# A change to a kernel

A Trainium2 kernel in Tile for eight cores. Each change is traced through the code before it is run; then its result is given, and at the end why.

## The inputs

From the reference program:

~~~python
D_MODEL = 1024
BATCH = 1
SEQ = 2048
DEPTH = 1
D_MIX = 2 * D_MODEL
D_ATT = D_MIX // 2
ATT_HEAD_DIM = 64
ATT_HEADS = D_ATT // ATT_HEAD_DIM
ATT_STEPS = 128
DILATIONS = (1, 4, 16)
D_SSM = D_MIX - D_ATT
SSM_HEAD_DIM = 64
SSM_HEADS = D_SSM // SSM_HEAD_DIM
SSM_GROUPS = 2
SSM_STATE = 128
CONV_WIDTH = 4
CHUNK = 128
D_CONV = D_SSM + 2 * SSM_GROUPS * SSM_STATE
D_IN_PROJ = 4 * D_ATT + D_SSM + D_CONV + SSM_HEADS
SPLITS = (D_ATT, 2 * D_ATT, 3 * D_ATT, 4 * D_ATT, 4 * D_ATT + D_SSM, 4 * D_ATT + D_SSM + D_CONV)
NORM_EPS = 1e-5
kernel_name = 'hybrid_dilated_attn_ssd_block'
_drawn_inputs = setup_float32
def setup_float32(seed: int = 0) -> dict:
    key = jax.random.key(0)
    ks = jax.random.split(key, 14)
    beta = (8.0 * DEPTH) ** -0.25
    f32 = jnp.float32
    x = jax.random.normal(ks[0], (BATCH, SEQ, D_MODEL), f32)
    col_scale = np.ones((D_IN_PROJ,), np.float32)
    col_scale[2 * D_ATT:3 * D_ATT] = beta
    col_scale[4 * D_ATT + D_SSM:4 * D_ATT + 2 * D_SSM] = beta
    w_in = jax.random.normal(ks[1], (DEPTH, D_MODEL, D_IN_PROJ), f32) * (D_MODEL ** -0.5) * jnp.asarray(col_scale)
    conv_w = jax.random.normal(ks[2], (DEPTH, CONV_WIDTH, D_CONV), f32) * (CONV_WIDTH ** -0.5)
    conv_b = 0.02 * jax.random.normal(ks[3], (DEPTH, D_CONV), f32)
    dt0 = jnp.exp(jax.random.uniform(ks[4], (DEPTH, SSM_HEADS), f32, math.log(1e-3), math.log(1e-1)))
    dt_bias = dt0 + jnp.log(-jnp.expm1(-dt0))
    a_log = jnp.log(jax.random.uniform(ks[5], (DEPTH, SSM_HEADS), f32, 1.0, 16.0))
    d_skip = 1.0 + 0.1 * jax.random.normal(ks[6], (DEPTH, SSM_HEADS), f32)
    att_norm_g = 1.0 + 0.1 * jax.random.normal(ks[7], (DEPTH, D_ATT), f32)
    ssm_norm_g = 1.0 + 0.1 * jax.random.normal(ks[8], (DEPTH, D_SSM), f32)
    w_out = jax.random.normal(ks[9], (DEPTH, D_MIX, D_MODEL), f32) * (D_MIX ** -0.5) * beta
    ln_g = 1.0 + 0.1 * jax.random.normal(ks[10], (DEPTH, D_MODEL), f32)
    ln_b = 0.02 * jax.random.normal(ks[11], (DEPTH, D_MODEL), f32)
    return {'x': x, 'w_in': w_in, 'conv_w': conv_w, 'conv_b': conv_b, 'dt_bias': dt_bias,
            'a_log': a_log, 'd_skip': d_skip, 'att_norm_g': att_norm_g, 'ssm_norm_g': ssm_norm_g,
            'w_out': w_out, 'ln_g': ln_g, 'ln_b': ln_b}
def setup_float32(seed=0):
    import zlib
    import numpy as np
    out = dict(_drawn_inputs(seed))
    spreads = {}
    factors = {'conv_b': 3.806, 'ln_b': 2.849, 'd_skip': 2.683}
    for name, (base, spread) in spreads.items():
        noise = np.random.default_rng([zlib.crc32(name.encode()), seed]).standard_normal(out[name].shape)
        drawn = base * np.exp(spread * noise) if base else spread * noise
        out[name] = __import__('jax').numpy.asarray(drawn.astype(out[name].dtype))
    for name, factor in factors.items():
        out[name] = (out[name] * factor).astype(out[name].dtype)
    return out
def setup_inputs():
    return {k: jnp.asarray(v).astype(jnp.bfloat16) for k, v in setup_float32(0).items()}
~~~

## The kernel

This version passes the check below.

~~~python
import numpy as np
import ml_dtypes
import concourse.bass as bass
from concourse import mybir
from concourse.libnrt import ArmIdentity, get_dma_mask_from_physical
BF = mybir.dt.bfloat16
F32 = mybir.dt.float32
ACTF = mybir.ActivationFunctionType
OP = mybir.AluOpType
DIL = (1, 4, 16)
ALPHA = 2.0 ** 0.25
EPS = 1e-5
NPBF = ml_dtypes.bfloat16
GS = {1: 32, 4: 10, 16: 4}
NG = {1: 4, 4: 13, 16: 32}
G0 = {1: 13, 4: 17, 16: 30}
def input_shard_spec():
    return {}
def _split3(v):
    v = np.asarray(v, np.float32)
    hi = v.astype(NPBF).astype(np.float32)
    mid = (v - hi).astype(NPBF).astype(np.float32)
    lo = (v - hi - mid).astype(NPBF).astype(np.float32)
    return hi, mid, lo
def _tables():
    p = np.arange(128)
    ident = np.eye(128)
    tri = (p[:, None] <= p[None, :]).astype(np.float32)
    ones = np.ones((128, 128))
    consts = np.concatenate([ident, tri, tri * 0.25, ones], axis=1).astype(NPBF)
    q = np.arange(2048)
    jl = {1: q % 128, 4: (q % 512) // 4, 16: q // 16}
    pat = np.zeros((64, 2048), np.float32)
    pat[1:4] = 1.0
    for di, d in enumerate(DIL):
        pat[4 + 3 * di:7 + 3 * di] = jl[d] - 64
        for g in range(NG[d]):
            pat[G0[d] + g] = (jl[d] // GS[d] == g)
    pat = pat.astype(NPBF)
    k = np.arange(256)[None, :]
    steps = p[:, None] + 128 - k
    base = np.where((steps >= 0) & (steps <= 128), -steps, -1e30).astype(np.float32)
    i64 = (p % 64)[:, None]
    k16 = np.arange(128)[None, :]
    b16 = []
    for H in range(2):
        stp = 64 * H + i64 - k16[:, :64 * (H + 1)]
        b16.append(np.where(stp >= 0, -stp, -1e30).astype(np.float32))
    base = np.concatenate([base] + b16, axis=1)
    aug = np.zeros((8, 128, 5, 128), np.float32)
    scol = np.zeros((8, 128, 6), np.float32)
    for c in range(8):
        for hh in range(2):
            slope = np.float32(2.0 ** (-8.0 * (2 * c + hh + 1) / 16))
            for v, (d, nxt) in enumerate(((1, 0), (1, 1), (4, 0), (4, 1), (16, 0))):
                s = np.float32(slope * d)
                r0 = 64 * hh
                aug[c, r0, v, :] = -1.0
                di = DIL.index(d)
                for i, t in enumerate(_split3(s * (p - 64 - 128 * nxt).astype(np.float32))):
                    aug[c, r0 + 1 + i, v, :] = t
                for i, t in enumerate(_split3(-s)):
                    aug[c, r0 + 4 + 3 * di + i, v, :] = t
                for g in range(NG[d]):
                    bad = (p // GS[d] < g) if nxt else (p // GS[d] > g)
                    aug[c, r0 + G0[d] + g, v, :] = np.where(bad, -1e30, 0.0)
            for di, d in enumerate(DIL):
                scol[c, :, hh * 3 + di] = slope * d
    same = (p[:, None] % 64 == p[None, :] % 64)
    pair = np.concatenate([0.5 * same, np.where(p[:, None] == p[None, :], 0.5, -0.5) * same], axis=1).astype(np.float32)
    return consts, pat, base, pair, aug.reshape(8, 128, 640).astype(NPBF), scol
def kernel(tc, ins, outs):
    nc = tc.nc
    x, w_in, w_out, out = ins["x"], ins["w_in"], ins["w_out"], outs[0]
    consts_np, pat_np, base_np, pair_np, aug_np, scol_np = _tables()
    t_const = nc.inline_tensor(consts_np, name="t_const")
    t_pat = nc.inline_tensor(pat_np, name="t_pat")
    t_base = nc.inline_tensor(base_np, name="t_base")
    t_pair = nc.inline_tensor(pair_np, name="t_pair")
    t_aug = nc.inline_tensor(aug_np, name="t_aug")
    t_scol = nc.inline_tensor(scol_np, name="t_scol")
    pid = nc.partition_id()
    GROUPS = [list(range(8))]
    by_logical = {ArmIdentity(i, n=128).logical: ArmIdentity(i, n=128) for i in range(128)}
    from contextlib import ExitStack
    with ExitStack() as st:
        cp = st.enter_context(tc.sbuf_pool(name="cp", bufs=1))
        ps = st.enter_context(tc.psum_pool(name="ps", bufs=6))
        pj = st.enter_context(tc.psum_pool(name="pj", bufs=2))
        wk = st.enter_context(tc.sbuf_pool(name="wk", bufs=2))
        early = ExitStack()
        ep = early.enter_context(tc.sbuf_pool(name="ep", bufs=1))
        def bank(dt=F32, shape=(128, 512)):
            return ps.tile(list(shape), dt, tag="ps", name="psb")
        def pbank():
            return pj.tile([128, 512], F32, tag="pj", name="pjb")
        HS = (slice(0, 64), slice(64, 128))
        S512 = lambda c: slice(c * 512, (c + 1) * 512)
        wo = cp.tile([128, 16, 1024], BF, name="wo")
        xT = [wo[:, 4 * c:4 * c + 4, :].rearrange("p a (b f) -> p (a b) f", b=2) for c in range(4)]
        offs = {"q": pid * 128, "k": pid * 128 + 1024, "v": pid * 128 + 2048,
                "xs": pid * 128 + 5120, "za": pid * 128 + 3072, "zs": pid * 128 + 4096}
        wt = {n: ep.tile([128, 8, 128], BF, name=f"w_{n}") for n in offs}
        wbc = ep.tile([128, 8, 64], BF, name="wbc")
        wdt = ep.tile([128, 8, 32], BF, name="wdt")
        def load_w(n, eng=None):
            (eng or nc.scalar).dma_start(out=wt[n][:], in_=w_in[0, :, bass.ds(offs[n], 128)].rearrange("(k p) c -> p k c", p=128))
        def load_x(c, eng=None, k0=0, k1=8):
            (eng or nc.sync).dma_start_transpose(out=xT[c][:, k0:k1, :], in_=x[0, c * 512:(c + 1) * 512, k0 * 128:k1 * 128])
        nc.vector.memset(wdt[:], 0.0)
        load_x(0)
        load_w("q")
        load_w("k")
        load_x(1)
        load_w("v")
        load_w("xs", nc.sync)
        bcoff = (pid & 4) * 32 + (pid & 1) * 64 + (pid & 2) * 128
        nc.sync.dma_start(out=wbc[:], in_=w_in[0, :, bass.ds(bcoff + 6144, 64)].rearrange("(k p) c -> p k c", p=128))
        nc.sync.dma_start(out=wdt[:, :, 0:2], in_=w_in[0, :, bass.ds(pid * 2 + 6656, 2)].rearrange("(k p) c -> p k c", p=128))
        zero = ep.tile([128, 512], BF, name="zero")
        nc.vector.memset(zero[:], 0.0)
        def warm(n, src):
            p = bank()
            for _ in range(n):
                nc.tensor.matmul(p[:], src[:, 0:128], src[:], start=True, stop=True)
        warm(25, zero)
        base = ep.tile([128, 448], F32, name="base")
        sm = cp.tile([128, 3, 2], BF, name="sm")
        scol = cp.tile([128, 6], F32, name="scol")
        nc.gpsimd.dma_start(out=scol[:], in_=t_scol[bass.ds(pid, 1), :, :].rearrange("a p f -> p (a f)"))
        nc.gpsimd.dma_start(out=base[:], in_=t_base[:])
        for i, n in enumerate(("dt_bias", "a_log", "d_skip")):
            nc.gpsimd.dma_start(out=sm[:, i, :], in_=ins[n][0:1, bass.ds(pid * 2, 2)].to_broadcast([128, 2]))
        consts = cp.tile([128, 512], BF, name="consts")
        nc.gpsimd.dma_start(out=consts[:], in_=t_const[:])
        ident, tri, gmask, ones = (consts[:, i * 128:(i + 1) * 128] for i in range(4))
        prm = cp.tile([32, 128], BF, name="prm")
        nc.vector.memset(prm[:], 0.0)
        prmb = ep.tile([1, 128], BF, name="prmb")
        cw, cb = ins["conv_w"], ins["conv_b"]
        def load_prm():
            for i, (o, n, at) in enumerate(((pid * 128, 128, 0), (bcoff + 1024, 64, 0), (bcoff + 1024, 64, 64))):
                row = 0 if i == 0 else 4
                nc.gpsimd.dma_start(out=prm[row:row + 4, at:at + n], in_=cw[0, :, bass.ds(o, n)])
                dst = prm[8:9] if i == 0 else prmb
                nc.gpsimd.dma_start(out=dst[:, at:at + n], in_=cb[:, bass.ds(o, n)])
            nc.gpsimd.dma_start(out=prm[10:18, :], in_=ins["att_norm_g"].rearrange("o (k p) -> (o k) p", p=128))
            nc.gpsimd.dma_start(out=prm[18:26, :], in_=ins["ssm_norm_g"].rearrange("o (k p) -> (o k) p", p=128))
        augL = cp.tile([128, 5, 128], BF, name="augL")
        qa = cp.tile([128, 2, 2048], BF, name="qa")
        qT, AUG = qa[:, 0, :], qa[:, 1, :]
        def late_loads():
            load_x(2); load_x(3)
            load_w("za", nc.sync); load_w("zs", nc.sync)
            nc.sync.dma_start(out=augL[:], in_=t_aug[bass.ds(pid, 1), :, :].rearrange("a p (v f) -> p (a v) f", v=5))
            nc.sync.dma_start(out=AUG[0:64, :], in_=t_pat[:])
            nc.sync.dma_start(out=AUG[64:128, :], in_=t_pat[:])
        late_loads()
        MK = {0: (0, 256), 1: (256, 512), (2, 0): (512, 576), (2, 1): (576, 704)}
        masks = ep.tile([128, 2, 704], F32, name="masks")
        for di, (a, b, o) in enumerate(((0, 256, 0), (0, 256, 256), (256, 448, 512))):
            for hh in range(2):
                nc.vector.tensor_scalar(masks[:, hh, o:o + b - a], base[:, a:b], scol[:, hh * 3 + di:hh * 3 + di + 1], None, OP.mult)
        load_prm()
        Vd = [cp.tile([128, 16, 3, 64], BF, name=f"V{d}") for d in DIL]
        nc.gpsimd.memset(Vd[0][:, :, 1:2, :], 1.0)
        vx = [nc.dram_tensor(f"vx{H}", [1024, 192], BF) for H in range(2)]
        prmT = cp.tile([128, 32], F32, name="prmT")
        dg = ep.tile([128, 4, 128], BF, name="dg")
        dcol = cp.tile([128, 1], F32, name="dcol")
        acol = cp.tile([128, 2], F32, name="acol")
        bl2 = cp.tile([128, 8], F32, name="bl2")
        nc.vector.memset(bl2[:, 0:1], float(np.log(0.25)))
        nc.vector.memset(bl2[:, 1:2], -0.5)
        nc.vector.memset(bl2[:, 2:8], 0.0)
        nc.vector.memset(bl2[:, 5:6], EPS / ALPHA ** 2)
        def params():
            pp = bank(BF, (128, 32))
            nc.tensor.transpose(pp[:], prm[:], ident[0:32, 0:32])
            nc.vector.tensor_copy(prmT[:], pp[:])
            for k in range(4):
                nc.vector.tensor_scalar(dg[:, k, :], ident, prmT[:, 4 + k:5 + k], None, OP.mult)
        def params2():
            nc.vector.tensor_scalar(dcol[0:64], sm[0:64, 2, 0:1], 0.5, None, OP.mult)
            nc.vector.tensor_scalar(dcol[64:128], sm[64:128, 2, 1:2], 0.5, None, OP.mult)
            nc.scalar.activation(acol[:], sm[:, 1, :], ACTF.Exp)
            nc.vector.tensor_scalar(acol[:], acol[:], -1.0, None, OP.mult)
        def proj(n, c):
            p = pbank()
            w = wt[n]
            for k in range(8):
                nc.tensor.matmul(p[:], w[:, k, :], xT[c][:, k, :], start=(k == 0), stop=(k == 7))
            return p
        big = cp.tile([128, 4, 2048], BF, name="big")
        kT, xsT, BT, CT = (big[:, i, :] for i in range(4))
        m = [cp.tile([128, 16, 2], BF, name=f"m{d}") for d in DIL]
        qk16 = cp.tile([128, 2, 16, 128], BF, name="qk16")
        q16, k16 = qk16[:, 0, :, :], qk16[:, 1, :, :]
        q4 = lambda t, n, r: t[:, n * 512 + r: (n + 1) * 512: 4]
        def ttr(dst, src, msk):
            jk = ep.tile([128, 256], BF, tag="junk", name="junk", bufs=2)
            n = src.shape[-1]
            nc.vector.tensor_tensor_reduce(jk[:, 0:n], src, msk, 1.0, -3e38, OP.add, OP.max, dst)
        def q_proj(c):
            p = proj("q", c)
            nc.scalar.mul(qT[:, S512(c)], p[:], 0.125)
            nc.gpsimd.tensor_copy(q16[:, :, c * 32:(c + 1) * 32], qT[:, S512(c)].rearrange("p (j r) -> p r j", r=16))
        def k_proj(c):
            p = proj("k", c)
            nc.scalar.copy(kT[:, S512(c)], p[:])
            nc.gpsimd.tensor_copy(k16[:, :, c * 32:(c + 1) * 32], kT[:, S512(c)].rearrange("p (j r) -> p r j", r=16))
        def v_proj(c):
            p = pbank()
            for i in range(4):
                for k in range(8):
                    nc.tensor.matmul(p[:, i * 128:(i + 1) * 128], xT[c][:, k, i * 128:(i + 1) * 128], wt["v"][:, k, :], start=(k == 0), stop=(k == 7))
            nc.scalar.copy(Vd[0][:, 4 * c:4 * c + 4, 0::2, :], p[:].rearrange("p (t h e) -> p t h e", t=4, h=2))
            if c % 2:
                H = c // 2
                flat = lambda t: t.rearrange("p t a e -> p t (a e)")
                nc.sync.dma_start(out=vx[H][:].rearrange("(b p) f -> p b f", p=128), in_=flat(Vd[0][:, 8 * H:8 * H + 8]))
                for n in range(2):
                    nc.sync.dma_start(out=flat(Vd[1][:, 8 * H + 4 * n:8 * H + 4 * n + 4]), in_=vx[H][512 * n:512 * n + 512, :].rearrange("(j r) f -> j r f", r=4))
                nc.sync.dma_start(out=flat(Vd[2][64 * H:64 * H + 64]), in_=vx[H][:].rearrange("(j r) f -> j r f", r=16))
        def pass1_d1(c, half):
            if True:
                S = [bank(), bank()]
                for b2 in range(2):
                    b = 4 * c + 2 * half + b2
                    lo = 128 if b == 0 else 0
                    for hh in range(2):
                        nc.tensor.matmul(S[hh][:, b2 * 256 + lo:(b2 + 1) * 256], qT[HS[hh], b * 128:(b + 1) * 128],
                                         kT[HS[hh], b * 128 - 128 + lo:(b + 1) * 128], start=True, stop=True)
                for b2 in range(2):
                    b = 4 * c + 2 * half + b2
                    lo = 128 if b == 0 else 0
                    for hh in range(2):
                        ttr(m[0][:, b, hh:hh + 1], S[hh][:, b2 * 256 + lo:(b2 + 1) * 256], masks[:, hh, lo:256])
        def pass1_d4(c, half):
            if True:
                S = [bank(), bank()]
                lo = 128 if c == 0 else 0
                for b2 in range(2):
                    r = 2 * half + b2
                    for hh in range(2):
                        if c > 0:
                            nc.tensor.matmul(S[hh][:, b2 * 256:b2 * 256 + 128], q4(qT, c, r)[HS[hh]], q4(kT, c - 1, r)[HS[hh]], start=True, stop=True)
                        nc.tensor.matmul(S[hh][:, b2 * 256 + 128:b2 * 256 + 256], q4(qT, c, r)[HS[hh]], q4(kT, c, r)[HS[hh]], start=True, stop=True)
                for b2 in range(2):
                    r = 2 * half + b2
                    for hh in range(2):
                        ttr(m[1][:, 4 * c + r, hh:hh + 1], S[hh][:, b2 * 256 + lo:(b2 + 1) * 256], masks[:, hh, 256 + lo:512])
        def pass1_d16(H, gs):
            nk = 64 * (H + 1)
            per = 512 // nk
            a, b = MK[(2, H)]
            for g in gs:
                S = [bank(), bank()]
                for i in range(per):
                    for rr in range(2):
                        r = 2 * (g * per + i) + rr
                        for hh in range(2):
                            nc.tensor.matmul(S[hh][64 * rr:64 * rr + 64, i * nk:(i + 1) * nk], q16[HS[hh], r, 64 * H:64 * H + 64], k16[HS[hh], r, 0:nk],
                                             start=True, stop=True)
                for i in range(per):
                    for hh in range(2):
                        ttr(m[2][:, 8 * H + g * per + i, hh:hh + 1], S[hh][:, i * nk:(i + 1) * nk], masks[:, hh, a:b])
        raw = ep.tile([128, 2051], BF, name="rawxs")
        nc.gpsimd.memset(raw[:, 0:3], 0.0)
        rbc = [ep.tile([128, 515], BF, name=f"rbc{H}") for H in range(2)]
        nc.gpsimd.memset(rbc[0][0:64, 0:3], 0.0)
        dtr = ep.tile([128, 2, 512], BF, name="dtr")
        bcx = [nc.dram_tensor(f"bcx{H}", [1024, 512], BF) for H in range(2)]
        zT = {n: cp.tile([128, 2048], BF, name=f"z{n}") for n in ("za", "zs")}
        def bc_proj(H):
            p = pbank()
            for k in range(8):
                for i in range(2):
                    nc.tensor.matmul(p[HS[i], :], wbc[:, k, :], xT[2 * H + i][:, k, :], start=(k == 0), stop=(k == 7), skip_group_check=True)
            nc.scalar.copy(rbc[H][:, 3:515], p[:])
            nc.scalar.copy(rbc[H][64:128, 0:3], p[0:64, 509:512])
            if H == 0:
                nc.scalar.copy(rbc[1][0:64, 0:3], p[64:128, 509:512])
        def dt_proj():
            p = pbank()
            for k in range(8):
                for c in range(4):
                    nc.tensor.matmul(p[32 * c:32 * c + 32, :], wdt[:, k, :], xT[c][:, k, :], start=(k == 0), stop=(k == 7), skip_group_check=True)
            nc.scalar.copy(dtr[:, 0, :], p[:])
            nc.vector.tensor_tensor(dtr[:, 1, :], p[:], dtr[:, 0, :], OP.subtract)
        def conv(src, o, wrow, brow, dst):
            if wrow == 0:
                wv = lambda k: prmT[:, k:k + 1]
                a = ep.tile([128, 512], F32, tag="conv", name="conv", bufs=2)
                nc.scalar.activation(a[:], src[:, o:o + 512], ACTF.Identity, bias=prmT[:, brow:brow + 1], scale=wv(0))
                for k in range(1, 4):
                    nc.vector.scalar_tensor_tensor(a[:], src[:, o + k:o + k + 512], wv(k), a[:], OP.mult, OP.add)
            else:
                a = bank()
                for k in range(4):
                    nc.tensor.matmul(a[:], dg[:, k, :], src[:, o + k:o + k + 512], start=(k == 0), stop=False)
                nc.tensor.matmul(a[:], prmb[:], ones[0:1, 0:1].to_broadcast([1, 512]), start=False, stop=True)
            t = wk.tile([128, 512], BF, tag="tanh", name="tanh")
            nc.scalar.activation(t[:], a[:], ACTF.Tanh, scale=0.5)
            nc.vector.scalar_tensor_tensor(dst, t[:], 1.0, a[:], OP.add, OP.mult)
        def exchange(H):
            sb = wk.tile([128, 512], BF, tag="sbc", name="sbc")
            conv(rbc[H], 0, 4, 9, sb[:])
            with tc.collective(replica_groups=GROUPS, shared_outs=[bcx[H][:]], sems=1) as cc:
                (recv,) = cc.sems
                cc.remote_dma_broadcast_einops(bcx[H][:], sb[:], remote_sem=recv, repeat="R p f -> S (R p) f")
                cc.wait_inc(recv, 16, acquire=[bcx[H][:]])
            for t, T in enumerate((BT, CT)):
                for i in range(2):
                    nc.gpsimd.dma_start(out=T[64 * i:64 * i + 64, H * 1024:(H + 1) * 1024].rearrange("p (t f) -> p t f", t=2),
                                      in_=bcx[H][bass.ds((pid & 4) * 128 + (2 * t + i) * 128, 128), :].rearrange("(t p) f -> p t f", t=2))
        def xs_proj(c):
            p = proj("xs", c)
            nc.scalar.copy(raw[:, 3 + c * 512:3 + (c + 1) * 512], p[:])
            conv(raw, c * 512, 0, 8, xsT[:, S512(c)])
        def gate(n, c):
            p = proj(n, c)
            t = wk.tile([128, 512], BF, tag="tanh", name="tanh")
            nc.scalar.activation(t[:], p[:], ACTF.Tanh, scale=0.5)
            nc.vector.scalar_tensor_tensor(zT[n][:, S512(c)], t[:], 1.0, p[:], OP.add, OP.mult)
        sv = {}
        cl = lambda n, d=F32: cp.tile([128, 32], d, name=n)
        c3 = lambda t: t.rearrange("p (c h) -> p c h", h=2)
        def dt_a():
            pd = bank(F32, (128, 32))
            for i in range(4):
                for j in range(2):
                    nc.tensor.matmul(pd[:].rearrange("p (c i h) -> p i c h", c=4, i=4)[:, i], dtr[:, j, i * 128:(i + 1) * 128],
                                     ident.rearrange("p (c f) -> p c f", f=32)[:, :, 0:2], start=(j == 0), stop=(j == 1))
            d0 = cl("d0")
            nc.vector.tensor_tensor(c3(d0[:]), c3(pd[:]), sm[:, 0:1, :].to_broadcast([128, 16, 2]), OP.add)
            ab = cl("ab")
            nc.scalar.activation(ab[:], d0[:], ACTF.Abs)
            nc.scalar.activation(ab[:], ab[:], ACTF.Exp, scale=-1.0)
            nc.scalar.activation(ab[:], ab[:], ACTF.Ln, bias=1.0)
            dt = cl("dt")
            nc.vector.scalar_tensor_tensor(dt[:], d0[:], 0.0, ab[:], OP.max, OP.add)
            hdt = cl("hdt")
            nc.vector.tensor_scalar(hdt[:], dt[:], 0.5, None, OP.mult)
            adt = cl("adt")
            nc.vector.tensor_tensor(c3(adt[:]), c3(dt[:]), acol[:].unsqueeze(1).to_broadcast([128, 16, 2]), OP.mult)
            ahi, alo = cl("ahi", BF), cl("alo", BF)
            nc.vector.tensor_copy(ahi[:], adt[:])
            nc.vector.tensor_tensor(alo[:], adt[:], ahi[:], OP.subtract)
            sv.update(hdt=hdt, ahi=ahi, alo=alo)
        def dt_b():
            ahi, alo = sv["ahi"], sv["alo"]
            pc = bank(F32, (128, 32))
            nc.tensor.matmul(pc[:], tri, ahi[:], start=True, stop=False)
            nc.tensor.matmul(pc[:], tri, alo[:], start=False, stop=True)
            pt = bank(F32, (128, 32))
            nc.tensor.matmul(pt[:], ones, ahi[:], start=True, stop=False)
            nc.tensor.matmul(pt[:], ones, alo[:], start=False, stop=True)
            cs, ncs, d2e, dec = cl("cs"), cl("ncs"), cl("d2e"), cl("dec")
            nc.vector.tensor_copy(cs[:], pc[:])
            nc.vector.tensor_scalar(ncs[:], cs[:], -1.0, None, OP.mult)
            nc.vector.tensor_tensor(d2e[:], pt[:], cs[:], OP.subtract)
            nc.scalar.activation(dec[:], pt[:], ACTF.Exp)
            nc.scalar.activation(d2e[:], d2e[:], ACTF.Exp)
            sv.update(cs=cs, ncs=ncs, d2e=d2e, dec=dec)
        def mrep(c):
            H, jo = c // 2, (c % 2) * 32
            R = [bank() for _ in range(3)]
            for hh in range(2):
                h = HS[hh]
                col = lambda t, idx: t[:, idx, hh:hh + 1].to_broadcast([128, 64])
                for i in range(4):
                    nc.tensor.matmul(R[0][h, i * 128:(i + 1) * 128], col(m[0], 4 * c + i), ident[:], start=True, stop=True)
                    nc.tensor.matmul(R[1][h, i::4], col(m[1], 4 * c + i), ident[:], start=True, stop=True)
                for r in range(16):
                    o = (r % 2) * 64 + jo
                    nc.tensor.matmul(R[2][h, r::16], col(m[2], 8 * H + r // 2), ident[:, o:o + 32], start=True, stop=True)
            t = wk.tile([128, 2, 512], BF, tag="mr", name="mr")
            nc.scalar.copy(t[:, 0, :], R[0][:])
            nc.scalar.copy(t[:, 1, :], R[2][:])
            nc.vector.tensor_tensor(t[:, 0, :], t[:, 0, :], R[1][:], OP.max)
            for lo in (0, 64):
                h = slice(lo, lo + 1)
                nc.vector.tensor_tensor(AUG[h, S512(c)], t[h, 0, :], t[h, 1, :], OP.max)
        def pt_tiles(c, v):
            i0 = 1 if (v == 1 and c == 0) else 0
            res = []
            S = [bank(), bank()]
            for hh in range(2):
                h = HS[hh]
                if v < 2:
                    rhs = AUG[h, c * 512 + i0 * 128:(c + 1) * 512]
                else:
                    rhs = AUG[h, S512(c)].rearrange("p (j r) -> p r j", r=4)
                nc.tensor.matmul(S[hh][:, i0 * 128:], augL[h, v, :], rhs, start=True, stop=False, skip_group_check=True)
            for i in range(i0, 4):
                for hh in range(2):
                    h = HS[hh]
                    if v < 2:
                        kb = 4 * c + i - v
                        l, r = kT[h, kb * 128:(kb + 1) * 128], qT[h, (4 * c + i) * 128:(4 * c + i + 1) * 128]
                    else:
                        l, r = q4(kT, c - (v - 2), i)[h], q4(qT, c, i)[h]
                    nc.tensor.matmul(S[hh][:, i * 128:(i + 1) * 128], l, r, start=False, stop=(i == 3), skip_group_check=True)
            for hh in range(2):
                P = wk.tile([128, 4, 128], BF, tag="P", name="P", bufs=12)
                pf = P[:].rearrange("p t q -> p (t q)")
                nc.scalar.activation(pf[:, i0 * 128:], S[hh][:, i0 * 128:], ACTF.Exp)
                sgn = 1 if v % 2 == 0 else -1
                nc.gpsimd.affine_select(P[:, i0:, :], P[:, i0:, :], [[0, 4 - i0], [sgn, 128]], OP.is_ge, 0.0, base=0, channel_multiplier=-sgn)
                res.append(P)
            return res
        def pt16(H):
            nk = 64 * (H + 1)
            res = []
            for g in range(2):
                S = [bank(), bank()]
                for hh in range(2):
                    h = HS[hh]
                    rhs = AUG[h, H * 1024:(H + 1) * 1024].rearrange("p (j r) -> p r j", r=16)[:, g * 8:(g + 1) * 8, :]
                    nc.tensor.matmul(S[hh][0:nk, :], augL[h, 4, 0:nk], rhs, start=True, stop=False, skip_group_check=True)
                for i in range(8):
                    r = g * 8 + i
                    for hh in range(2):
                        h = HS[hh]
                        nc.tensor.matmul(S[hh][0:nk, i * 64:(i + 1) * 64], k16[h, r, 0:nk], q16[h, r, H * 64:(H + 1) * 64],
                                         start=False, stop=(i == 7), skip_group_check=True)
                for hh in range(2):
                    P = wk.tile([128, 8, 64], BF, tag="P16", name="P16", bufs=4)
                    nc.scalar.activation(P[0:nk].rearrange("p t q -> p (t q)"), S[hh][0:nk, :], ACTF.Exp)
                    nc.gpsimd.affine_select(P[0:nk], P[0:nk], [[0, 8], [1, 64]], OP.is_ge, 0.0, base=64 * H, channel_multiplier=-1)
                    res.append(P)
            return res
        attT, ssmT = zT["za"], zT["zs"]
        at = {}
        def att_p(c, v):
            at.setdefault(c, {})[v] = pt_tiles(c, v)
        def att_p16(H):
            at[("p16", H)] = pt16(H)
        def att_pv(c):
            H = c // 2
            nk = 64 * (H + 1)
            tiles, P16 = at[c], at[("p16", H)]
            O = [bank(), bank()]
            vsl = lambda di, t, hh: Vd[di][:, t, hh:hh + 2, :]
            for hh in range(2):
                first = True
                for i in range(4):
                    nc.tensor.matmul(O[hh][:, i * 128:(i + 1) * 128], vsl(0, 4 * c + i, hh), tiles[0][hh][:, i, :], start=first, stop=False, skip_group_check=True)
                    first = False
                for i in range(4):
                    if 4 * c + i > 0:
                        nc.tensor.matmul(O[hh][:, i * 128:(i + 1) * 128], vsl(0, 4 * c + i - 1, hh), tiles[1][hh][:, i, :], start=False, stop=False, skip_group_check=True)
                for i in range(4):
                    nc.tensor.matmul(O[hh][:, i::4], vsl(1, 4 * c + i, hh), tiles[2][hh][:, i, :], start=False, stop=False, skip_group_check=True)
                    if c > 0:
                        nc.tensor.matmul(O[hh][:, i::4], vsl(1, 4 * c - 4 + i, hh), tiles[3][hh][:, i, :], start=False, stop=False, skip_group_check=True)
                for r in range(16):
                    P = P16[(r // 8) * 2 + hh]
                    jo = (c % 2) * 32
                    nc.tensor.matmul(O[hh][:, r::16], Vd[2][0:nk, r, hh:hh + 2, :], P[0:nk, r % 8, jo:jo + 32],
                                     start=False, stop=(r == 15), skip_group_check=True)
            Lr = wk.tile([1, 2, 512], BF, tag="Lr", name="Lr", bufs=2)
            nc.scalar.copy(Lr[:, 0, :], O[0][64:65, :])
            nc.scalar.copy(Lr[:, 1, :], O[1][0:1, :])
            tiles["O"], tiles["L"] = O, Lr
        def att_l(c):
            Lr = at[c]["L"]
            pl = bank(F32, (128, 8))
            for hh in range(2):
                for i in range(4):
                    nc.tensor.matmul(pl[:, hh * 4 + i:hh * 4 + i + 1], Lr[:, hh, i * 128:(i + 1) * 128], ones[0:1, 0:1], start=True, stop=True)
            rc = wk.tile([128, 8], F32, tag="rc", name="rc")
            nc.vector.reciprocal(rc[:], pl[:])
            rcb = wk.tile([128, 8], BF, tag="rcb", name="rcb")
            nc.vector.tensor_copy(rcb[:], rc[:])
            at[c]["rcb"] = rcb
        def att_o(c):
            O, rcb = at[c]["O"], at[c]["rcb"]
            pr = bank()
            for hh in range(2):
                for i in range(4):
                    nc.tensor.matmul(pr[HS[hh], i * 128:(i + 1) * 128], rcb[:, hh * 4 + i:hh * 4 + i + 1].to_broadcast([128, 64]), ident[:], start=True, stop=True)
            gz = wk.tile([128, 512], BF, tag="gz", name="gz")
            nc.vector.tensor_tensor(gz[:], pr[:], zT["za"][:, S512(c)], OP.mult)
            for hh in range(2):
                nc.vector.tensor_tensor(attT[HS[hh], S512(c)], O[hh][HS[hh], :], gz[HS[hh], :], OP.mult)
        hst = cp.tile([128, 5, 128], F32, name="hst")
        nc.vector.memset(hst[:, 4, :], 0.0)
        sd = {}
        r4 = "p (t f) -> p t f"
        def ssd_g(g):
            pg = bank()
            for i in range(4):
                sl = slice((4 * g + i) * 128, (4 * g + i + 1) * 128)
                nc.tensor.matmul(pg[:, i * 128:(i + 1) * 128], BT[:, sl], CT[:, sl], start=True, stop=True)
            Gm = wk.tile([128, 4, 128], BF, tag="Gm", name="Gm")
            nc.vector.tensor_tensor(Gm[:], pg[:].rearrange(r4, t=4), gmask.unsqueeze(1).to_broadcast([128, 4, 128]), OP.mult)
            sd[g] = {"Gm": Gm, "M": [], "C": []}
        def ssd_m(g, hh):
            s, go, d = sv, 8 * g, sd[g]
            pc = bank()
            for i in range(4):
                idx = go + 2 * i + hh
                for j, a in enumerate((s["ahi"], s["alo"])):
                    nc.tensor.matmul(pc[:, i * 128:(i + 1) * 128], a[:, idx:idx + 1].to_broadcast([128, 128]), tri,
                                     start=(i == 0 and j == 0), stop=(i == 3 and j == 1), skip_group_check=True)
            E = wk.tile([128, 512], BF, tag="E", name="E")
            nc.scalar.activation(E[:], pc[:], ACTF.Exp, bias=bl2[:, 0:1])
            D = wk.tile([128, 4, 128], F32, tag="D", name="D")
            csb = s["cs"][:].rearrange("p (c h) -> p c h", h=2)[:, go // 2:go // 2 + 4, hh:hh + 1].to_broadcast([128, 4, 128])
            nc.vector.tensor_tensor(D[:], pc[:].rearrange(r4, t=4), csb, OP.min)
            Dx = wk.tile([128, 4, 128], BF, tag="Dx", name="Dx")
            for i in range(4):
                idx = go + 2 * i + hh
                nc.scalar.activation(Dx[:, i, :], D[:, i, :], ACTF.Exp, bias=s["ncs"][:, idx:idx + 1])
            M = wk.tile([128, 4, 128], BF, tag="M", name="M", bufs=4)
            nc.vector.tensor_tensor(M[:], d["Gm"][:], Dx[:], OP.mult)
            Cp = wk.tile([128, 512], BF, tag="Cp", name="Cp", bufs=4)
            nc.gpsimd.tensor_tensor(Cp[:], CT[:, S512(g)], E[:], OP.mult)
            d["M"].append(M)
            d["C"].append(Cp)
        def ssd_t(g):
            s, go, d = sv, 8 * g, sd[g]
            px = bank(BF, (128, 4, 128))
            for i in range(4):
                nc.tensor.transpose(px[:, i, :], xsT[:, (4 * g + i) * 128:(4 * g + i + 1) * 128], ident[:])
            xg = wk.tile([128, 8, 64], BF, tag="xg", name="xg")
            xgd = wk.tile([128, 8, 64], BF, tag="xgd", name="xgd")
            pxv = px[:].rearrange("p t (h e) -> p (t h) e", h=2)
            nc.vector.tensor_tensor(xg[:], pxv, s["hdt"][:, go:go + 8].unsqueeze(2).to_broadcast([128, 8, 64]), OP.mult)
            nc.gpsimd.tensor_tensor(xgd[:], xg[:], s["d2e"][:, go:go + 8].unsqueeze(2).to_broadcast([128, 8, 64]), OP.mult)
            pb = bank(BF, (128, 4, 128))
            for i in range(4):
                nc.tensor.transpose(pb[:, i, :], BT[:, (4 * g + i) * 128:(4 * g + i + 1) * 128], ident[:])
            Bs = wk.tile([128, 4, 128], BF, tag="Bs", name="Bs")
            nc.scalar.copy(Bs[:], pb[:])
            d.update(xg=xg, xgd=xgd, Bs=Bs)
        def ssd_s(g):
            s, go, d = sv, 8 * g, sd[g]
            pst = bank()
            for i in range(4):
                nc.tensor.matmul(pst[:, i * 128:(i + 1) * 128], d["Bs"][:, i, :], d["xgd"][:, 2 * i:2 * i + 2, :], start=True, stop=True)
            prev = wk.tile([128, 4, 128], BF, tag="prev", name="prev")
            nc.vector.tensor_copy(hst[:, 0, :], hst[:, 4, :])
            for i in range(4):
                for hh in range(2):
                    idx = go + 2 * i + hh
                    hs = slice(hh * 64, hh * 64 + 64)
                    nc.vector.scalar_tensor_tensor(hst[:, i + 1, hs], hst[:, i, hs], s["dec"][:, idx:idx + 1],
                                                   pst[:, i * 128 + hh * 64:i * 128 + hh * 64 + 64], OP.mult, OP.add)
            nc.scalar.copy(prev[:], hst[:, 0:4, :])
            d["prev"] = prev
        def ssd_y(g):
            d = sd[g]
            Ms, Cs, xg, prev = d["M"], d["C"], d["xg"], d["prev"]
            py = bank()
            for i in range(4):
                for hh in range(2):
                    o = py[hh * 64:hh * 64 + 64, i * 128:(i + 1) * 128]
                    nc.tensor.matmul(o, xg[:, 2 * i + hh, :], Ms[hh][:, i, :], start=(i == 0), stop=False, skip_group_check=True)
                    nc.tensor.matmul(o, prev[:, i, hh * 64:hh * 64 + 64], Cs[hh][:, i * 128:(i + 1) * 128], start=False, stop=(i == 3), skip_group_check=True)
            yv = wk.tile([128, 512], BF, tag="yv", name="yv")
            nc.vector.scalar_tensor_tensor(yv[:], xsT[:, S512(g)], dcol[:], py[:], OP.mult, OP.add)
            nc.gpsimd.tensor_tensor(ssmT[:, S512(g)], yv[:], zT["zs"][:, S512(g)], OP.mult)
        def weave(*streams):
            items = []
            for si, (lo, hi, L) in enumerate(streams):
                tot, cum = sum(c for c, _ in L), 0.0
                for n, (c, f) in enumerate(L):
                    items.append((lo + (hi - lo) * (cum + c / 2) / tot, si, n, f))
                    cum += c
            for _, _, _, f in sorted(items, key=lambda t: t[:3]):
                f()
        def th(cost, f, *a):
            return (cost, lambda: f(*a))
        def p1(c):
            return [th(0.6, pass1_d1, c, h) for h in range(2)] + [th(0.6, pass1_d4, c, h) for h in range(2)]
        def att(c):
            return [th(1.2, att_p, c, v) for v in range(4) if v < 3 or c > 0] + [th(2.5, att_pv, c), th(0.5, att_l, c), th(0.6, att_o, c)]
        def ssd(g):
            return [th(0.4, ssd_g, g), th(0.6, ssd_m, g, 0), th(0.6, ssd_m, g, 1), th(0.6, ssd_t, g), th(0.4, ssd_s, g), th(1.0, ssd_y, g)]
        def d16(H):
            return [th(0.7, pass1_d16, H, (g,)) for g in range(1 + H)]
        def wo_load(i):
            nc.sync.dma_start(out=wo[:, 4 * i:4 * i + 4, :], in_=w_out[0, 512 * i:512 * (i + 1), :].rearrange("(k p) c -> p k c", p=128))
        rx = {(t, 0): cp.tile([128, 8, 128], BF, name=f"rx{t}0") for t in "as"}
        rx.update({(t, c): cp.tile([128, 8, 64], BF, name=f"rx{t}{c}") for t in "as" for c in (2, 3)})
        mix = {"a": attT, "s": ssmT}
        def a2a(parts, seg, stream=None):
            lo, n = (0, 1024) if seg == 0 else (512 * seg, 512)
            with tc.collective(replica_groups=GROUPS, shared_outs=[rx[t, seg][:] for t in parts], sems=1, stream=stream) as cc:
                tot = 0
                for t in parts:
                    tot += cc.remote_dma_broadcast_einops(rx[t, seg][:], mix[t][:, lo:lo + n].rearrange("p (s f) -> p s f", s=8),
                                                          remote_sem=cc.sems[0], rearrange="R p S f -> S p R f")
                cc.wait_inc(cc.sems[0], tot, acquire=[rx[t, seg][:] for t in parts])
                return cc.last_trigger
        P = 2.12
        lpc = {}
        def late_tiles():
            early.close()
            lp = lpc["lp"] = st.enter_context(tc.sbuf_pool(name="lp", bufs=1))
            lpc["ev", 0] = big[:].rearrange("p a (b f) -> p (a b) f", b=2)
            lpc["ev", 2] = qk16[:].rearrange("p a r j -> p (a r j)").rearrange("p (r f) -> p r f", r=8)
            lpc["ev", 3] = qa[:].rearrange("p a (b f) -> p (a b) f", b=4)
            lng = lpc["lng"] = lp.tile([128, 2, 1024], BF, name="lng")
            lnq = lpc["lnq"] = lp.tile([128, 2, 512], BF, name="lnq")
            xr[0] = lp.tile([128, 1024], BF, name="xr0")
            nc.sync.dma_start(out=xr[0][:], in_=x[0, bass.ds(pid * 128, 128), :])
            for i, n in enumerate(("ln_g", "ln_b")):
                nc.sync.dma_start(out=lng[:, i, :], in_=ins[n][0:1, :].to_broadcast([128, 1024]))
            for c in (2, 3):
                xr[c] = lp.tile([128, 512], BF, name=f"xr{c}")
            for h in range(2):
                for i, n in enumerate(("ln_g", "ln_b")):
                    nc.sync.dma_start(out=lnq[HS[h], i, :], in_=ins[n][0:1, S512(h)].to_broadcast([64, 512]))
                for c in (2, 3):
                    nc.sync.dma_start(out=xr[c][HS[h], :], in_=x[0, bass.ds(pid * 64 + c * 512, 64), S512(h)])
            pair = lpc["pair"] = lp.tile([128, 256], F32, name="pair")
            nc.sync.dma_start(out=pair[:], in_=t_pair[:])
        xr, vv, stats = {}, {}, {}
        def wo_scale(k):
            nc.vector.tensor_scalar(wo[:, k, :], wo[:, k, :], prmT[:, 10 + k:11 + k], None, OP.mult)
        A2 = ALPHA * ALPHA
        def rms(t, seg):
            r = rx["as"[t], seg]
            f = r.shape[-1]
            sq = wk.tile([128, 8, 128], BF, tag="sq", name="sq", bufs=1)
            nc.scalar.activation(sq[:, :, 0:f], r[:], ACTF.Square)
            pq = bank(F32, (128, 1))
            for o in range(0, 128, f):
                for k in range(8):
                    nc.tensor.matmul(pq[o:o + f, :], sq[:, k, 0:f], ones[:, 0:1], start=(k == 0), stop=(k == 7))
            sc = wk.tile([128, 1], F32, tag="sc", name="sc", bufs=4)
            nc.vector.tensor_scalar(sc[:], pq[:], A2 / 1024.0, 4 * EPS * A2, OP.mult, OP.add)
            nc.gpsimd.tensor_tensor(sc[:], sc[:], bl2[:, 1:2], OP.pow)
            rx["sc", seg, t] = sc
        def out_mm(t, n, first):
            ns = slice(n * 512, (n + 1) * 512)
            r = rx["as"[t], 0]
            po = pbank()
            for k in range(8):
                nc.tensor.matmul(po[:], r[:, k, :], wo[:, 8 * t + k, ns], start=(k == 0), stop=(k == 7))
            if 0 not in vv:
                vv[0] = lpc["lp"].tile([128, 1024], F32, name="v0")
                stats[0] = wk.tile([128, 2, 6], F32, tag="stats", name="stats")
            v = vv[0]
            nc.vector.scalar_tensor_tensor(v[:, ns], po[:], rx["sc", 0, t][:], (xr[0] if first else v)[:, ns], OP.mult, OP.add)
            if not first:
                nc.vector.bn_stats(stats[0][:, n, :], v[:, ns])
        def out_mmq(c, t, first):
            r = rx["as"[t], c]
            po = pbank()
            for k in range(8):
                for n in range(2):
                    nc.tensor.matmul(po[HS[n], :], r[:, k, :], wo[:, 8 * t + k, S512(n)], start=(k == 0), stop=(k == 7), skip_group_check=True)
            if c not in vv:
                vv[c] = lpc["lp"].tile([128, 512], F32, name=f"v{c}")
            v = vv[c]
            nc.vector.scalar_tensor_tensor(v[:], po[:], rx["sc", c, t][:], (xr[c] if first else v)[:], OP.mult, OP.add)
        def out_ln():
            v = vv[0]
            mv = wk.tile([128, 2], F32, tag="mv", name="mv")
            nc.vector.bn_aggr(mv[:], stats[0][:].rearrange("p a b -> p (a b)"))
            rs = wk.tile([128, 1], F32, tag="rs", name="rs")
            nc.vector.tensor_scalar(rs[:], mv[:, 1:2], EPS / A2, None, OP.add)
            nc.gpsimd.tensor_tensor(rs[:], rs[:], bl2[:, 1:2], OP.pow)
            lp, lng = lpc["lp"], lpc["lng"]
            ob = lpc["ob", 0] = lp.tile([128, 1024], BF, name="ob0")
            for i in range(2):
                ns = S512(i)
                nc.vector.scalar_tensor_tensor(v[:, ns], v[:, ns], mv[:, 0:1], lng[:, 0, ns], OP.subtract, OP.mult)
                nc.vector.scalar_tensor_tensor(ob[:, ns], v[:, ns], rs[:], lng[:, 1, ns], OP.mult, OP.add)
        def out_lnq(c):
            v, lp, lnq, pair = vv[c], lpc["lp"], lpc["lnq"], lpc["pair"]
            stat = wk.tile([128, 6], F32, tag="statq", name="statq")
            nc.vector.bn_stats(stat[:], v[:])
            mv = wk.tile([128, 2], F32, tag="mv", name="mv")
            nc.vector.bn_aggr(mv[:], stat[:])
            pm = bank(F32, (128, 4))
            nc.tensor.matmul(pm[:, 0:2], pair[:, 0:128], mv[:], start=True, stop=True)
            nc.tensor.matmul(pm[:, 2:3], pair[:, 128:256], mv[:, 0:1], start=True, stop=True)
            mc = wk.tile([128, 3], F32, tag="mc", name="mc")
            nc.vector.tensor_tensor(mc[:], pm[:, 0:3], bl2[:, 4:7], OP.add)
            rs = wk.tile([128, 1], F32, tag="rs", name="rs")
            nc.vector.scalar_tensor_tensor(rs[:], mc[:, 2:3], mc[:, 2:3], mc[:, 1:2], OP.mult, OP.add)
            nc.gpsimd.tensor_tensor(rs[:], rs[:], bl2[:, 1:2], OP.pow)
            ob = lpc["ob", c] = lp.tile([128, 512], BF, name=f"ob{c}")
            nc.vector.scalar_tensor_tensor(v[:], v[:], mc[:, 0:1], lnq[:, 0, :], OP.subtract, OP.mult)
            nc.vector.scalar_tensor_tensor(ob[:], v[:], rs[:], lnq[:, 1, :], OP.mult, OP.add)
        def gather(cc, sem, c):
            for arm in tc.SwitchCoreId([mybir.EngineType.Pool], n=128):
                rank = arm.logical % 8
                to = by_logical[arm.logical - rank]
                cc.remote_dma(lpc["ev", c][:, rank, :], lpc["ob", c][:], remote_sem=sem, pid=to.pa.pnc, routing_id=to.pa.rid,
                              dma_engine_mask=get_dma_mask_from_physical(int(arm), int(to)))
        def gathered(cc, sem, c):
            for arm in tc.SwitchCoreId([mybir.EngineType.Pool], n=128):
                if arm.logical % 8 == 0:
                    masks_in = [get_dma_mask_from_physical(int(by_logical[arm.logical + r]), int(arm)) for r in range(8)]
                    cc.wait_inc(sem, sum(bin(mk).count("1") for mk in masks_in), acquire=[lpc["ev", c]])
        def out_write(c, after=None):
            for n in range(2):
                if c == 0:
                    o, e = out[0, 0:1024, S512(n)].rearrange("(r p) c -> p r c", p=128), lpc["ev", 0][:, :, S512(n)]
                else:
                    o, e = out[0, S512(c), S512(n)].rearrange("(r p) c -> p r c", p=64), lpc["ev", c][HS[n], :, :]
                w = nc.sync.dma_start(out=o, in_=e)
                if after is not None:
                    tc.add_manual_dep(w.ins, after.ins.name, mybir.DependencyInfo(mybir.DependencyClass.Sync, mybir.DependencyReason.DATA),
                                      reason="the exchange goes ahead of the store on the DMA engines")
        def out_half(t, first):
            return [th(P, out_mm, t, n, first) for n in range(2)]
        ws = lambda ks: [th(0.1, wo_scale, k) for k in ks]
        pr = lambda *L: [th(P, f, *a) for f, *a in L]
        q_proj(0); k_proj(0)
        weave((0, 13.5, pr((v_proj, 0), (q_proj, 1), (k_proj, 1), (xs_proj, 0), (bc_proj, 0))), (0, 10, p1(0)), (6.4, 6.5, [th(0.1, params)]),
              (13.5, 26, pr((q_proj, 2), (k_proj, 2), (v_proj, 1), (bc_proj, 1), (dt_proj,))), (13.6, 13.7, [th(0.1, exchange, 0), th(0.1, params2)]),
              (11, 18, p1(1)), (18, 21, d16(0)), (21, 26, [th(1.6, mrep, 0), th(1.6, mrep, 1)]), (26, 26.1, [th(0.1, exchange, 1)]),
              (26, 30, [th(1, dt_a), th(1, dt_b)]),
              (26, 88, pr((gate, "za", 0), (q_proj, 3), (k_proj, 3), (gate, "zs", 0), (xs_proj, 1), (gate, "za", 1), (gate, "zs", 1), (v_proj, 2), (v_proj, 3),
                          (xs_proj, 2), (gate, "zs", 2), (gate, "za", 2), (xs_proj, 3), (gate, "zs", 3), (gate, "za", 3))),
              (26, 62, [th(2.5, att_p16, 0)] + att(0) + att(1)), (31, 66, ssd(0) + ssd(1)),
              (36, 46, p1(2)), (46, 56, p1(3)), (58, 63, d16(1)),
              (67, 68, [th(1, a2a, "s", 0, "s"), th(1, a2a, "a", 0)]),
              (62, 98, [th(1.6, mrep, 2), th(1.6, mrep, 3), th(2.5, att_p16, 1)] + att(2)), (90, 116, att(3)[:-3]),
              (66, 102, ssd(2) + ssd(3) + [th(0.1, a2a, "s", 3, "s")]),
              (102.1, 102.2, [th(0.1, a2a, "sa", 2)]),
              (86, 93, [th(1, wo_load, 0), th(1, wo_load, 1), th(1, wo_load, 2), th(1, wo_load, 3)]),
              (92, 98, ws(range(12))), (80, 84, [th(1, rms, 0, 0), th(1, rms, 1, 0)]),
              (94, 115, [th(0.01, late_tiles)] + out_half(0, True) + ws(range(12, 16)) + out_half(1, False) + [th(0.1, out_ln)]))
        rms(1, 2)
        att_pv(3)
        att_l(3)
        att_o(3)
        out_mmq(2, 1, True)
        evs = [lpc["ev", c] for c in (0, 2, 3)]
        with tc.collective(replica_groups=GROUPS, shared_outs=evs + [rx["a", 3][:]], sems=4, stream="gather", alternate_barrier_sems=True) as cc:
            gather(cc, cc.sems[0], 0)
            n = cc.remote_dma_broadcast_einops(rx["a", 3][:], attT[:, S512(3)].rearrange("p (s f) -> p s f", s=8),
                                               remote_sem=cc.sems[3], rearrange="R p S f -> S p R f")
            rms(0, 2)
            out_mmq(2, 0, False)
            rms(1, 3)
            out_mmq(3, 1, True)
            gathered(cc, cc.sems[0], 0)
            cc.wait_inc(cc.sems[3], n, acquire=[rx["a", 3][:]])
            out_write(0)
            rms(0, 3)
            out_mmq(3, 0, False)
            out_lnq(2)
            gather(cc, cc.sems[1], 2)
            gathered(cc, cc.sems[1], 2)
            out_write(2)
            out_lnq(3)
            gather(cc, cc.sems[2], 3)
            gathered(cc, cc.sems[2], 3)
        out_write(3)
~~~

## The check

Each version is built for the chip and then run in the instruction-level simulator with its race detector on. The run must end, and the outputs must be finite and agree with the reference within bounds. A version can fail by a data race, a semaphore race, a deadlock, NaN or inf, wrong values, a read of memory that it has not written, or a refusal by the build. The simulator fills memory that was never written with NaN and refuses most reads of bytes that still belong to an earlier tile. Tile gives a tile its slot at its first write; tiles of one tag take their slots in the order in which the code first writes them, while other ready work may be reordered; a deadlock over slots is found when the kernel is built. The race detector takes semaphore waits and drains, with what follows from them, as order. Queue order serves between TensorE's matmuls and transposes, except in the row-tile case below; on another engine it does not order a compute instruction's write after an earlier compute instruction's read, whatever the distance. It also counts as data races, when nothing orders them, two engines on one PSUM bank and 32-partition quadrant, reads included; two matmuls from different row tiles of one tiling mode into one bank and quadrant; and two Pool instructions in which different Q7 cores both read or both write the same 16 partitions, the cores being counted from each operand's start partition. A wait on an engine's compute instruction covers its earlier compute instructions. Most reads of SBUF or PSUM bytes last written under another tensor's name are refused, padding included.

## Change 1, to the kernel above

~~~diff
--- before.py
+++ after.py
@@ -507,15 +507,12 @@
                                      start=(i == 0 and j == 0), stop=(i == 3 and j == 1), skip_group_check=True)
             E = wk.tile([128, 512], BF, tag="E", name="E")
             nc.scalar.activation(E[:], pc[:], ACTF.Exp, bias=bl2[:, 0:1])
-            D = wk.tile([128, 4, 128], F32, tag="D", name="D")
-            csb = s["cs"][:].rearrange("p (c h) -> p c h", h=2)[:, go // 2:go // 2 + 4, hh:hh + 1].to_broadcast([128, 4, 128])
-            nc.vector.tensor_tensor(D[:], pc[:].rearrange(r4, t=4), csb, OP.min)
             Dx = wk.tile([128, 4, 128], BF, tag="Dx", name="Dx")
             for i in range(4):
                 idx = go + 2 * i + hh
-                nc.scalar.activation(Dx[:, i, :], D[:, i, :], ACTF.Exp, bias=s["ncs"][:, idx:idx + 1])
+                nc.scalar.activation(Dx[:, i, :], pc[:, i * 128:(i + 1) * 128], ACTF.Exp, bias=s["ncs"][:, idx:idx + 1])
             M = wk.tile([128, 4, 128], BF, tag="M", name="M", bufs=4)
-            nc.vector.tensor_tensor(M[:], d["Gm"][:], Dx[:], OP.mult)
+            nc.vector.scalar_tensor_tensor(M[:], Dx[:], 1.0, d["Gm"][:], OP.min, OP.mult)
             Cp = wk.tile([128, 512], BF, tag="Cp", name="Cp", bufs=4)
             nc.gpsimd.tensor_tensor(Cp[:], CT[:, S512(g)], E[:], OP.mult)
             d["M"].append(M)
@@ -621,7 +618,7 @@
             nc.sync.dma_start(out=pair[:], in_=t_pair[:])
         xr, vv, stats = {}, {}, {}
         def wo_scale(k):
-            nc.vector.tensor_scalar(wo[:, k, :], wo[:, k, :], prmT[:, 10 + k:11 + k], None, OP.mult)
+            (nc.gpsimd if k % 8 > 4 else nc.vector).tensor_scalar(wo[:, k, :], wo[:, k, :], prmT[:, 10 + k:11 + k], None, OP.mult)
         A2 = ALPHA * ALPHA
         def rms(t, seg):
             r = rx["as"[t], seg]
@@ -747,9 +744,9 @@
             gathered(cc, cc.sems[0], 0)
             cc.wait_inc(cc.sems[3], n, acquire=[rx["a", 3][:]])
             out_write(0)
+            out_lnq(2)
             rms(0, 3)
             out_mmq(3, 0, False)
-            out_lnq(2)
             gather(cc, cc.sems[1], 2)
             gathered(cc, cc.sems[1], 2)
             out_write(2)
~~~

### Trace

1. Hunks in order.
 - `ssd_m`: tile `D` (tag "D") and `csb` go. ACT `Exp` reads PSUM `pc` directly with bias `ncs`. The clamp moves after the exponential as `scalar_tensor_tensor(M, Dx, 1.0, Gm, min, mult)`.
 - `wo_scale`: k = 5, 6, 7, 13, 14, 15 move from Vector to Pool, touching `wo[:, k, :]` and `prmT`.
 - Tail: `out_lnq(2)` moves ahead of `rms(0, 3)` and `out_mmq(3, 0, False)`. Tags touched include statq, mv, mc, rs, ps and sc.

2. Algebra of the first hunk. `pc[:, i*128:(i+1)*128]` holds cs[q] on every partition, from the broadcast `ahi`/`alo` columns against `tri`. Before, Dx = exp(min(cs[q], cs[p]) - cs[p]). Now Dx = exp(cs[q] - cs[p]), then min with 1. Exp is monotone, so the two agree, and `bl2` and `E` are untouched. Indices for g=0, hh=0: i=0 gives idx 0, i=3 gives idx 6. For g=3, hh=1: i=3 gives idx 24+6+1 = 31, the last of 32 columns. `ncs` is written in `dt_b`, woven before 30, and `ssd(0)` starts at 31.

3. Does the exponential overflow? For q < p, cs[q] - cs[p] is positive. With raw dt near unit normal, dt averages roughly 1.6·dt0, so a head with a = 16 and dt0 = 0.1 accumulates about 128·16·0.15 ≈ 300 across a chunk. That exceeds the fp32 limit near 88. Heads with a·dt0 above about 0.43 overflow, and one of sixteen very probably does. Dx (BF) can therefore hold +inf for q well below p.

4. Does that inf reach an output? The next operation is min with 1.0, giving 1, and only then the multiply by `Gm`. `Gm` is `pg` times `gmask`, and `gmask` is `tri * 0.25`, zero for p > q. Thus 1·0 = 0, and inf·0 is never formed. Operand order closes it: op0 applies to Dx and the scalar, op1 brings in Gm. No other line reads Dx. Whether the simulator objects to an inf in an intermediate tile is not printed; the check as worded demands finite outputs. This stays an open risk.

5. Precision at p <= q: the exponent is at most zero apart from rounding between `pc` and `cs`, so Dx is the same bf16 value as before, with min catching a slight excess over 1. No value shift.

6. PSUM order on `pc`: the readers are now `E` and four Dx activations, all ACT, after PE writes. The Vector read is gone, and the wait that went with it protected only that read. Tile derives the release from the remaining ACT readers. The bank holds 512 fp32 columns, and each slice of 128 stays within it. The Vector operation has two SBUF inputs, both from partition 0, shapes [128,4,128] each.

7. Pool `wo_scale`: can Pool take it? Operands are SBUF bf16 with an fp32 `[128,1]` column, and no PSUM is involved. The Trainium skill does not list `tensor_scalar` restrictions for Pool. `prmT` is written by `params` at 6.4. `wo_load(1)` (k 4–7) and `wo_load(3)` (k 12–15) fall before 93, while the scales run from 92 to 98 and inside the 94–115 stream. Tile tracks DMA, then Pool, then PE on each slice, even where weaving interleaves them.

8. Q7 cores: each call covers partitions 0–127 from start 0, so core k keeps 16k..16k+15. Neighbouring Pool instructions with the same span use the same mapping. The skill's warning about Pool instructions reading another core's output does not apply, as the transfer is in place per partition.

9. Could Pool's queue form a cycle? A scale waits for its `wo` DMA, which waits for PE reads of `xT`. The last is `gate("za", 3)`, near 86. None of those waits for a later Pool instruction. The scales precede `out_mm` reads, so the order is consistent.

10. Tail move: `vv[2]` is final after `out_mmq(2, 0, False)`, printed earlier in the block. `out_lnq(2)` needs `lnq`, `pair` and `bl2`, all loaded. Tags mv, rs, mc and statq keep their sequence: lnq(2), then lnq(3). `sc` order is unchanged. `pm` now takes its ps slot before `pq` of `rms(0,3)`; both have short reads and release. `ob2` is written before `gather(cc, cc.sems[1], 2)`, which follows. Semaphore counts are unchanged.

11. Weighing: no race, slot or count fault appears. The riskiest new access is the unclamped Exp into Dx, closed by `OP.min` preceding `OP.mult` with `Gm`. If anything fails, it is the inf on the way there, E. The forecast is a pass, with that doubt.

Verdict before the run: it passes the check (chance of passing: 62 in 100).

### Result

The version produced NaN or inf.

~~~text
concourse.bass_interp.WorkerFailure: Worker process crashed during simulation: 4 (exit code 1), 7 (exit code 1), 8 (exit code 1)
Worker 4 raised bass_rust.NonfiniteError: dt.float32@psb_951_set:[[512, 128], [1, 128]]_acted has 130 nonfinite elements, 0.79345703125%
(The other workers' errors are in this exception's `raised`, and on stderr.)
~~~

## Trying a fix

Step 3 found the overflow; step 4's open risk is real. Worker 4's 130 nonfinite elements, 0.793% of 16384, fit one 128x128 `Exp` slice of `psb_951`. The exponent must be bounded before `Exp`; an in-place clamp of `pc` after `E` needs no `D`.

~~~diff
--- before.py
+++ after.py
@@ -508,4 +508,6 @@
             E = wk.tile([128, 512], BF, tag="E", name="E")
             nc.scalar.activation(E[:], pc[:], ACTF.Exp, bias=bl2[:, 0:1])
+            csb = s["cs"][:].rearrange("p (c h) -> p c h", h=2)[:, go // 2:go // 2 + 4, hh:hh + 1].to_broadcast([128, 4, 128])
+            nc.vector.tensor_tensor(pc[:].rearrange(r4, t=4), pc[:].rearrange(r4, t=4), csb, OP.min)
             Dx = wk.tile([128, 4, 128], BF, tag="Dx", name="Dx")
             for i in range(4):
~~~

With `pc` at most `cs`, every `Exp` into `Dx` has a nonpositive argument, so no slice overflows; `E` still reads the unclamped sums because Tile makes the Vector write wait for it. `D` stays gone, and the min with 1.0 stays as a harmless bound. The new risk is an fp32 PSUM operation in place. The Pool `tensor_scalar` and the moved `out_lnq(2)` may not yet have been simulated, so a fault there could still show. Chance of passing: 83 in 100.

The patched version passed the check.

The pass bears out the cause: with `pc` clamped before `Exp`, the inf is gone. The passing version also contains the Pool `wo_scale` and the moved `out_lnq(2)`, so neither of them fails this check; it was not run on a chip. The patch cures the fault and keeps `D` out, but gives up the saved Vector operation: `Dx` again waits for it. The `OP.min` with 1.0 is now idle.

## Why change 1 failed

The check lists "NaN or inf" as a failure, and the simulator applied it to the activation's own result. Before the change, `OP.min` against `csb` kept that exponent at or below zero.

On a chip only the checker objects: by the code +inf would be clamped to 1 by `OP.min` and then multiplied by the zero of `gmask`, giving a finite `M` (not run).

The trace in hindsight. Step 3 reached the overflow, and step 4 followed it rightly to a finite `M`, but left the intermediate open with "the check as worded demands finite outputs". That read only one sentence of the check, which also lists "NaN or inf" among the ways a version fails, without confining it to the outputs. Step 11 is false where it calls the unclamped Exp "closed" by `OP.min`: that instruction runs after the Exp and cannot keep its result finite. Step 11 also named "the inf on the way there" as the likeliest failure, yet the forecast stayed a pass. Its closing "E" names the wrong place if it means the tile `E`: the sums in `pc` are never positive, so `E` stays finite, and the message names a slice of 128 columns, where the activation into `E` reads all 512. With the overflow judged very probable and "NaN or inf" on the printed list, a failure by inf was the better forecast.

Step 6 is right about order, and step 2's algebra holds for `M`.

To carry over. When a clamp is moved from before an `Exp` to after it, bound the unclamped exponent over the masked positions too, and count an inf in the activation's own result as a failure of this check even if a later `min` would make it finite.
